# A change to a kernel

A Trainium2 kernel in raw Bass. Each change is traced through the code before it is run; then its result is given, and at the end why.

## The inputs

From the reference program:

~~~python
D_MODEL = 1024
BATCH = 1
SEQ = 1024
DEPTH = 1
N_META = 16
D_CONV = D_MODEL
CONV_WIDTH = 31
HG_HEADS = 8
HG_DK = 128
HG_DV = D_MODEL // HG_HEADS
D_HK = HG_HEADS * HG_DK
D_HV = HG_HEADS * HG_DV
CHUNK = 64
EPS = 1e-6
SPLIT_SIZES = (D_CONV, D_CONV, D_CONV, D_HK, D_HK, D_HV, D_HV, D_MODEL, D_MODEL)
D_IN = D_CONV * 3 + D_HK * 2 + D_HV * 2 + D_MODEL * 2
_first_inputs = first_inputs
_narrow_inputs = first_inputs
LEFT_CHUNKS = 8
BAND = (LEFT_CHUNKS + 1) * CHUNK
ATT_HEAD_DIM = 64
ATT_HEADS = D_MODEL // 128
ATT_WIDTH = ATT_HEADS * ATT_HEAD_DIM
REL_CLIP = 128
CONV_CH = D_MODEL // 4
CONV_K = 3
SG_WIDTH = D_MODEL // 4
SG_GROUPS = 4
SG_GROUP_DIM = SG_WIDTH // SG_GROUPS
SG_BLOCK = 128
GROUP_DIM = 64
MIX_WIDTH = ATT_WIDTH + CONV_CH + SG_WIDTH
N_GROUPS = MIX_WIDTH // GROUP_DIM
IN_WIDTH = 3 * ATT_WIDTH + 3 * CONV_CH + 2 * SG_WIDTH
D_FF = 4 * D_MODEL
_first_inputs_2 = second_inputs
_narrow_inputs_2 = second_inputs
D_MIX = D_MODEL
OFF_Q = 0
def setup_inputs(seed=0):
    out = dict(first_inputs(seed))
    for name, value in second_inputs(seed + 1).items():
        if name != "x":
            out[name + "_2"] = value
    for name, value in third_inputs(seed + 2).items():
        if name != "x":
            out[name + "_3"] = value
    return out
def setup_inputs(seed=0):
    import zlib
    import numpy as np
    out = dict(_drawn_inputs(seed))
    spreads = {}
    factors = {'rel_bias_2': 2.765}
    for name, (base, spread) in spreads.items():
        noise = np.random.default_rng([zlib.crc32(name.encode()), seed]).standard_normal(out[name].shape)
        drawn = base * np.exp(spread * noise) if base else spread * noise
        out[name] = __import__('jax').numpy.asarray(drawn.astype(out[name].dtype))
    for name, factor in factors.items():
        out[name] = (out[name] * factor).astype(out[name].dtype)
    return out
~~~

## The kernel

This version passes the check below. Parts that the changes do not touch are left out, as marked.

~~~python
from contextlib import ExitStack
import numpy as np
import concourse.bass as bass
from concourse import mybir
F = mybir.dt.float32
FR = mybir.dt.float32r
I32 = mybir.dt.int32
ACT = mybir.ActivationFunctionType
ALU = mybir.AluOpType
AX = mybir.AxisListType.X
P = 128
D_MODEL = 1024
T = 1024
KT = 8
META = 16
TM = T + META
TAPS = 31
HIST = TAPS - 1
EPS = 1e-6
LN_EPS = 1e-5
HALVES = (64, 32, 16, 8, 4, 2, 1)
ALPHA = 2.0 ** 0.25
NEG = -1e30
BAND = 640
VECS = {}
# ... lines 26 to 32 left out
NVEC = _n
CONSTS = {}
# ... lines 35 to 40 left out
NCONST = _n
class Lane:
    def __init__(self, eng, sem):
        self.eng, self.sem, self.count, self.seen = eng, sem, 0, {}
    def after(self, *tokens):
        for t in tokens:
            if t is None:
                continue
            if isinstance(t, list):
                self.after(*t)
                continue
            sem, value = t
            if self.seen.get(id(sem), 0) < value:
                self.eng.wait_ge(sem, value)
                self.seen[id(sem)] = value
        return self.eng
    def mark(self, instruction):
        self.count += 1
        instruction.then_inc(self.sem, 1)
        return (self.sem, self.count)
class Port:
    def __init__(self, lane, sem):
        self.lane, self.sem, self.count = lane, sem, 0
    def start(self, out, in_, *tokens):
        if self.count:
            self.lane.after((self.sem, self.count))
        self.lane.after(*tokens)
        self.count += 16
        self.lane.eng.dma_start(out, in_).then_inc(self.sem, 16)
        return (self.sem, self.count)
class Slot:
    def __init__(self, ap):
        self.ap, self.free = ap, []
class Ring:
    def __init__(self, slots):
        self.slots, self.n = slots, 0
    def take(self):
        s = self.slots[self.n % len(self.slots)]
        self.n += 1
        return s
def program(nc, A, stage=99):
    ctx = ExitStack()
    def sem(name):
        return ctx.enter_context(nc.semaphore(name))
    PE = Lane(nc.tensor, sem("pe_done"))
    VE = Lane(nc.vector, sem("dve_done"))
    SE = Lane(nc.scalar, sem("act_done"))
    GP = Lane(nc.gpsimd, sem("pool_done"))
    SP = Lane(nc.sync, sem("sp_done"))
    def sb(name, shape, dt=F, scope=ctx):
        return scope.enter_context(nc.sbuf_tensor(name, shape, dt))
# ... lines 92 to 98 left out
    psum = ctx.enter_context(nc.psum_tensor("psum", [P, 8, 512], F))
    def V(name, i=0, n=1):
        return vec[:, VECS[name][0] + i:VECS[name][0] + i + n]
    def C(name, parts=P):
        a, w = CONSTS[name]
        return cst[0:parts, a:a + w]
    ident, ones = C("ident"), C("ones")
    selA8 = C("selA8").rearrange("p (h m) -> p h m", h=8)
    selB8 = C("selB8", 8).rearrange("p (h m) -> p h m", h=8)
    selA4 = C("selA4").rearrange("p (t m) -> p t m", t=4)
    selB4 = C("selB4", 8).rearrange("p (t m) -> p t m", t=4)
    pairs = Ring([Slot(psum[:, 0:2, :]), Slot(psum[:, 2:4, :])])
    small = Slot(psum[:, 4, :])
    aux = Ring([Slot(psum[:, 5, :]), Slot(psum[:, 6, :]), Slot(psum[:, 7, :])])
    load_port = Ring([Port(SP, sem(f"ld{i}")) for i in range(4)])
    store_port = Ring([Port(SP, sem(f"st{i}")) for i in range(4)])
    w_port = [Port(SP, sem(f"wt{i}")) for i in range(2)]
    stores = []
    def load(out, in_, *tokens):
        return load_port.take().start(out, in_, *tokens)
    def store(out, in_, *tokens):
        t = store_port.take().start(out, in_, *tokens)
        stores.append(t)
        return t
    def act(out, in_, func, *tokens, **kw):
        return SE.mark(SE.after(*tokens).activation(out, in_, func, **kw))
    def tt(out, a, b, op, *tokens, lane=None):
        lane = lane or VE
        return lane.mark(lane.after(*tokens).tensor_tensor(out, a, b, op))
    def ts(out, a, s1, s2, op0, op1, *tokens):
        if s2 is None:
            return VE.mark(VE.after(*tokens).tensor_scalar(out, a, s1, None, op0))
        return VE.mark(VE.after(*tokens).tensor_scalar(out, a, s1, s2, op0, op1))
    def stt(out, a, s, b, op0, op1, *tokens):
        return VE.mark(VE.after(*tokens).scalar_tensor_tensor(out, a, s, b, op0, op1))
    def copy(out, in_, *tokens):
        return VE.mark(VE.after(*tokens).tensor_copy(out, in_))
    def recip(out, in_, *tokens):
        return VE.mark(VE.after(*tokens).reciprocal(out, in_))
    def zero(out, value, *tokens):
        return VE.mark(VE.after(*tokens).memset(out, value))
    def fp(ap):
        return ap.bitcast(F)
    jobs = []
    def pump(n=1):
        for _ in range(n):
            if not jobs:
                return
            try:
                next(jobs[0])
            except StopIteration:
                jobs.pop(0)
    def drain_jobs():
        while jobs:
            pump()
    def finish(job):
        while job in jobs:
            pump()
    NSLAB = A["wts"].shape[0]
    raw_free = [[], []]
# ... lines 159 to 161 left out
    def w_fetch(i):
        if i < NSLAB and i not in raw_got:
            raw_got[i] = w_port[i % 2].start(raw[:, i % 2, :], A["wts"][i], raw_free[i % 2])
    def w_split(i):
        if i < NSLAB and i not in w_got:
            w_fetch(i)
            s = i % 2
            a = act(wh[:, s, :], raw[:, s, :], ACT.Copy, raw_got[i], w_free[s])
            b = tt(wl[:, s, :], raw[:, s, :], fp(wh[:, s, :]), ALU.subtract, a, w_free[s], lane=GP)
            raw_free[s] = [a, b]
            w_got[i] = [a, b]
    slab_no = [0]
    def next_slab():
        i = slab_no[0]
        slab_no[0] += 1
        w_split(i)
        w_fetch(i + 1)
        w_split(i + 1)
        w_fetch(i + 2)
        return i
    h_ready = [[] for _ in range(KT)]
    h_free = [[] for _ in range(KT)]
    def three(i, k):
        s = i % 2
        a, b = wh[:, s, k * 128:(k + 1) * 128], wl[:, s, k * 128:(k + 1) * 128]
        return a, b
    def gemm_fm(meta=False, last=False, src=None, ready=None, nk=KT, koff=0, slab=None, base=0):
        own = slab is None
        i = next_slab() if own else slab
        srch, srcl = src or (hh, hl)
        ready = h_ready if ready is None else ready
        off = META if src is None else 0
        pr = pairs.take()
        PE.after(w_got[i], pr.free)
        if meta:
            PE.after(small.free)
        frees = []
        for k in range(nk):
            PE.after(ready[k])
            a, b = three(i, k + base)
            n = 0
            for w, x in ((a, srch), (b, srch), (a, srcl)):
                first, final = k == 0 and n == 0, k == nk - 1 and n == 2
                for j in range(2):
                    ins = nc.tensor.matmul(pr.ap[:, j, :], w, x[:, k, off + j * 512:off + (j + 1) * 512],
                                           start=first, stop=final)
                if meta:
                    ins = nc.tensor.matmul(small.ap[:, 0:META], w, x[:, k, 0:META], start=first, stop=final)
                n += 1
            if last and k < nk - 1:
                frees.append([PE.mark(ins)])
            if k < nk - 1:
                pump()
        done = PE.mark(ins)
        frees.append([done])
        if own:
            w_free[i % 2] = [done]
        if last:
            for k in range(nk):
                h_free[k] = frees[k]
        pump()
        return pr, done, i
    def gemm_tm(meta=False, last=False):
        i = next_slab()
        pr = pairs.take()
        PE.after(w_got[i], pr.free, *h_ready)
        if meta:
            PE.after(small.free)
        tiles = [(pr.ap[:, t // 4, (t % 4) * 128:(t % 4) * 128 + 128], META + t * 128, 128) for t in range(8)]
        if meta:
            tiles.append((small.ap[0:META, 128:256], 0, META))
        for n, (out, c0, w) in enumerate(tiles):
            for k in range(KT):
                a, b = three(i, k)
                for q, (x, y) in enumerate(((hh, a), (hh, b), (hl, a))):
                    ins = nc.tensor.matmul(out, x[:, k, c0:c0 + w], y, start=(k == 0 and q == 0),
                                           stop=(k == KT - 1 and q == 2))
            if n < 8:
                pump()
        done = PE.mark(ins)
        w_free[i % 2] = [done]
        if last:
            for k in range(KT):
                h_free[k] = [done]
        return pr, done
    def put_h(k, src, *tokens, c0=META, n=T):
        a = act(hh[:, k, c0:c0 + n], src, ACT.Copy, *tokens, h_free[k])
        b = tt(hl[:, k, c0:c0 + n], src, fp(hh[:, k, c0:c0 + n]), ALU.subtract, a, *tokens)
        return [a, b]
    t_vec = load(vec[:, :], A["vec"])
    t_cst = load(cst[:, :], A["cst"])
    for ln in (PE, VE, SE, GP):
        ln.after(t_vec, t_cst)
    def flat(ap):
        return ap.rearrange("p a b -> p (a b)")
    O = B0 = sb("B0", [P, KT, T])
    s0 = ExitStack()
    X0 = sb("X0", [P, KT, TM], F, s0)
    sq0 = sb("sq0", [P, 2, TM], F, s0)
    R0 = sb("R0", [P, TM], F, s0)
    def sums(tiles, sqs, width, lhs=ones, square=True, rows=P, meta=False, tag=None):
        pr = pairs.take()
        PE.after(pr.free)
        if meta:
            PE.after(small.free)
        n = len(tiles)
        for t, (ap, toks) in enumerate(tiles):
            if square:
                q = sqs.take()
                a = act(q.ap[:, 0:width], ap, ACT.Square, toks, q.free)
                src = q.ap
            else:
                a, src = toks, ap
            PE.after(a)
            l = lhs(t) if callable(lhs) else lhs
            off = META if meta else 0
            for j in range(2):
                ins = nc.tensor.matmul(pr.ap[0:rows, j, :], l, src[:, off + j * 512:off + (j + 1) * 512],
                                       start=(t == 0), stop=(t == n - 1))
            if meta:
                ins = nc.tensor.matmul(small.ap[0:rows, 0:META], l, src[:, 0:META],
                                       start=(t == 0), stop=(t == n - 1))
            d = PE.mark(ins)
            if square:
                q.free = [d]
        return pr, d
    tx = [load(X0[:, k, :], A["xin"][k]) for k in range(KT)]
    sqr = Ring([Slot(sq0[:, i, :]) for i in range(2)])
    pr, d = sums([(X0[:, k, :], tx[k]) for k in range(KT)], sqr, TM, meta=True)
    a = act(R0[:, META:TM], flat(pr.ap), ACT.Sqrt, d, scale=1.0 / 1024, bias=EPS)
    b = act(R0[:, 0:META], small.ap[:, 0:META], ACT.Sqrt, d, scale=1.0 / 1024, bias=EPS)
    pr.free, small.free = [a], [b]
    r = recip(R0[:, :], R0[:, :], a, b)
    for k in range(KT):
        c = stt(X0[:, k, :], X0[:, k, :], V("norm_g", k), R0[:, :], ALU.mult, ALU.mult, r, tx[k], d)
# ... lines 297 to 313 left out
    lbv = sb("lbv", [P, 4, 8], F, s1)
    t_mask = load(flat(masks[:, :, :]), A["masks"], s0_done)
    z1 = zero(rmask[:, :], 1.0, s0_done)
    z2 = zero(rmask[:, META:TM].rearrange("p (c t) -> p c t", c=8)[:, :, 0:1], 0.0, z1)
    mx = tt(lbv[:, 0, :], V("lb0", 0, 8), V("lb1", 0, 8), ALU.max, s0_done)
    l0 = tt(lbv[:, 1, :], V("lb0", 0, 8), lbv[:, 0, :], ALU.subtract, mx)
    l1 = tt(lbv[:, 2, :], V("lb1", 0, 8), lbv[:, 0, :], ALU.subtract, mx)
    e0 = act(lbv[:, 1, :], lbv[:, 1, :], ACT.Exp, l0)
    e1 = act(lbv[:, 2, :], lbv[:, 2, :], ACT.Exp, l1)
    l2 = tt(lbv[:, 0, :], lbv[:, 1, :], lbv[:, 2, :], ALU.add, e0, e1)
    l3 = recip(lbv[:, 0, :], lbv[:, 0, :], l2)
    l4 = tt(lbv[:, 1, :], lbv[:, 1, :], lbv[:, 0, :], ALU.mult, l3)
    l5 = ts(lbv[:, 2, :], lbv[:, 1, :], -1.0, 1.0, ALU.mult, ALU.add, l4)
    lb_ready = [l4, l5]
    LB = lbv[:, 1, :]
    OML = lbv[:, 2, :]
    wk = Ring([Slot(work[:, i, :]) for i in range(4)])
    Aslot, kdslot, sslot = Slot(Ab), Slot(kdT), Slot(Sb)
    hd_free = [[], []]
    o_ready = [None] * 8
    A4 = lambda ap: ap.rearrange("p (c t) -> p c t", c=8)
    def half(ap, hs):
        v = ap.rearrange("p (n b) -> p n b", b=2 * hs)
        return v[:, :, 0:hs], v[:, :, hs:2 * hs]
    def hgrn(h, s, tf, tq, tv):
        f, kk, q, v = fb[:, s, :], kb[:, s, :], qb[:, s, :], vb[:, s, :]
        a = ts(f, f, OML[:, h:h + 1], LB[:, h:h + 1], ALU.mult, ALU.add, tf, lb_ready)
        tk = ts(kk, f, -1.0, 1.0, ALU.mult, ALU.add, a, hd_free[s])
        a = ts(f, f, 2.0 ** -63, None, ALU.max, None, a, tk)
        yield
        a = act(f, f, ACT.Ln, a)
        w = wk.take()
        cum = w.ap
        tb = VE.mark(VE.after(a, z2, w.free).tensor_tensor_scan(cum, rmask[:, :], f, 0.0, ALU.mult, ALU.add))
        tb = copy(f, cum, tb)
        w.free = [tb]
        yield
        bx, kx = f[:, META:TM], kk[:, META:TM]
        lastb = A4(bx)[:, :, 127:128]
        te1 = act(ebl[:, s, 0:1], f[:, META - 1:META], ACT.Exp, tb, hd_free[s])
        te2 = act(ebl[:, s, 1:9], lastb.rearrange("p c o -> p (c o)"), ACT.Exp, tb, hd_free[s])
        w = wk.take()
        c1 = tt(A4(w.ap[:, META:TM]), lastb.to_broadcast([P, 8, 128]), A4(bx), ALU.subtract, tb, w.free)
        c2 = tt(w.ap[:, 0:META], f[:, META - 1:META].to_broadcast([P, META]), f[:, 0:META], ALU.subtract,
                tb, w.free)
        e = act(w.ap, w.ap, ACT.Exp, c1, c2)
        kd = tt(w.ap, w.ap, kk, ALU.mult, e, tk)
        yield
        yield
        kfree = []
        for half_ in range(2):
            x = aux.take()
            PE.after(kd, x.free)
            for c in range(4):
                ins = nc.tensor.transpose(x.ap[:, c * 128:(c + 1) * 128],
                                          w.ap[:, META + (4 * half_ + c) * 128:META + (4 * half_ + c + 1) * 128],
                                          ident)
            d = PE.mark(ins)
            g = act(kdT[:, half_ * 512:(half_ + 1) * 512], x.ap, ACT.Copy, d, kdslot.free)
            x.free = [g]
            kfree.append(g)
            yield
        x = aux.take()
        PE.after(x.free)
        d = PE.mark(nc.tensor.transpose(x.ap[0:META, 0:128], w.ap[:, 0:META], ident))
        w.free = [d]
        gm = act(kdm[:, :], x.ap[0:META, 0:128], ACT.Copy, d, kdslot.free)
        x.free = [gm]
        yield
        x = aux.take()
        PE.after(x.free, gm, tv)
        d = PE.mark(nc.tensor.matmul(x.ap[:, 0:128], kdm[:, :], vm[:, s, :], start=True, stop=True))
        ss = copy(Sb[:, 0:128], x.ap[:, 0:128], d, sslot.free)
        x.free = [ss]
        yield
        for g in range(2):
            x = aux.take()
            PE.after(x.free, kfree[g])
            n = 4 if g == 0 else 3
            for c in range(4 * g, 4 * g + n):
                ins = nc.tensor.matmul(x.ap[:, (c % 4) * 128:(c % 4 + 1) * 128], kdT[:, c * 128:(c + 1) * 128],
# ... lines 395 to 402 left out
        kdslot.free = [d]
# ... lines 404 to 470 left out
        w2.free = [d]
        Aslot.free, sslot.free = [d], [d]
# ... lines 473 to 480 left out
        pr.free, small.free = [a], [b]
        tf = [a, b]
        pr, d, _ = gemm_fm()
        tq = act(qb[:, s, :], flat(pr.ap), ACT.Silu, d, hd_free[s])
        pr.free = [tq]
# ... lines 486 to 488 left out
        pr.free, small.free = [a], [b]
# ... lines 490 to 493 left out
    GR = nc.dram_tensor("keep_gr", [KT, P, T], F, kind="Internal").ap()
    GC = nc.dram_tensor("keep_gc", [KT, P, T], F, kind="Internal").ap()
    SZ = nc.dram_tensor("keep_sz", [KT, P, T], F, kind="Internal").ap()
    gr_kept, gc_kept, sz_kept = [None] * 8, [None] * 8, [None] * 8
    def gate_out(buf, dram, m, func):
        pr, d, _ = gemm_fm()
        a = act(buf.ap, flat(pr.ap), func, d, buf.free)
        pr.free = [a]
        t = store(dram[m], buf.ap, a)
        buf.free = [t]
        return t
    gbuf = Ring([Slot(qb[:, 0, :]), Slot(vb[:, 0, :])])
    for g in gbuf.slots:
        g.free = [hd_free[0]]
# ... lines 508 to 521 left out
        q.free = [s1_done]
    pr, d = sums([(O[:, h, :], [o_ready[h]]) for h in range(8)], tr, T, lhs=lambda h: selA8[:, h, :], rows=8)
    a = act(R8[:, :], flat(pr.ap[0:8, :, :]), ACT.Sqrt, d, s1_done, scale=1.0 / 128, bias=EPS)
    pr.free = [a]
# ... lines 526 to 530 left out
        q.free = [za, s1_done]
# ... lines 532 to 537 left out
        pr.free, small.free = [a], [b]
# ... lines 539 to 541 left out
        pr.free, small.free = [a2], [b2]
        t = tt(u.ap[:, HIST - META:], u.ap[:, HIST - META:], w.ap, ALU.mult, a, b, a2, b2)
        w.free = [t]
# ... lines 545 to 547 left out
        u.free = [c]
# ... lines 549 to 552 left out
        pr.free = [a]
# ... lines 554 to 561 left out
        q.free = [t]
        o_ready[m] = t
        sz_kept[m] = gate_out(tr.take(), SZ, m, ACT.Silu)
    def conv_norm():
# ... lines 566 to 593 left out
        R = sg[:, 0, 0:T]
        for j in range(2):
            a = act(R[:, j * 512:(j + 1) * 512], xs[j].ap, ACT.Sqrt, d, sgs[0].free, scale=1.0 / 1024, bias=EPS)
            xs[j].free = [a]
        r = recip(R, R, a)
        yield
        for k in range(8):
            q = tr.take()
            ld = load(q.ap, SZ[k], sz_kept[k], q.free)
            t = tt(Cb[:, k, :], Cb[:, k, :], R, ALU.mult, r, c_ready[k])
            a = act(Cb[:, k, :], Cb[:, k, :], ACT.Silu, t, scale=V("ln_g", k), bias=V("ln_b", k))
            t = tt(Cb[:, k, :], Cb[:, k, :], q.ap, ALU.mult, a, ld)
            q.free = [t]
            c_ready[k] = t
            yield
    jobs.append(conv_norm())
    gb = Ring([Slot(av[:, 0, 0:T]), Slot(av[:, 1, 0:T])])
    gb.slots[0].free, gb.slots[1].free = avs[0].free, avs[1].free
    for m in range(8):
        pr, d, _ = gemm_fm(last=(m == 7))
        buf = gb.take()
        a = act(buf.ap, flat(pr.ap), ACT.Sigmoid, d, buf.free)
        pr.free = [a]
        gc_kept[m] = store(GC[m], buf.ap, a)
        buf.free = [gc_kept[m]]
# ... lines 619 to 621 left out
    M = Cb
    m_ready = [None] * 8
    split_c = [list(t) for t in h_ready]
    gl = Ring([Slot(tmp[:, i, :]) for i in range(3)])
    for a_, b_ in zip(gl.slots, tr.slots):
        a_.free = b_.free
    def fetch(dram, m, kept):
        q = gl.take()
        return q, load(q.ap, dram[m], kept, q.free)
    nxt = fetch(GC, 0, gc_kept[0])
    for m in range(8):
# ... lines 633 to 637 left out
        pr.free, q.free = [t], [t]
# ... lines 639 to 649 left out
        pr.free = [t]
        t = tt(M[:, m, :], M[:, m, :], q.ap, ALU.add, t, m_ready[m])
        q.free = [t]
# ... lines 653 to 655 left out
    class Stats:
        def __init__(self, ring):
            self.banks = [aux.take(), aux.take()]
            self.ring, self.n, self.wait = ring, 0, None
        def add(self, ap, *tokens):
            q = self.ring.take()
            a = act(q.ap, ap, ACT.Square, q.free, *tokens)
            self.flush()
            self.wait = (q, a)
        def flush(self):
# ... lines 666 to 672 left out
            for j in range(2):
                ins = nc.tensor.matmul(self.banks[j].ap, ones, q.ap[:, j * 512:(j + 1) * 512],
                                       start=(self.n == 0), stop=(self.n == 7))
            self.d = PE.mark(ins)
            q.free = [self.d]
            self.n += 1
        def inverse_root(self, R, eps, *tokens):
            self.flush()
            out = []
            for j in range(2):
                r = R[:, j * 512:(j + 1) * 512]
                a = act(r, self.banks[j].ap, ACT.Sqrt, self.d, *tokens, scale=1.0 / 1024, bias=eps)
                self.banks[j].free = [a]
                out.append(recip(r, r, a))
            return out
    X = O
    x_ready = [None] * 8
    st = Stats(Ring([Slot(sg[:, i, 0:T]) for i in range(2)]))
    for q in st.ring.slots:
        q.free = [sgs[0].free, sgs[1].free, c_ready]
    def fetch_x(m):
        q = gl.take()
        return q, load(q.ap, A["xin"][m][:, META:TM], q.free)
    nxt = fetch_x(0)
    for m in range(8):
# ... lines 698 to 702 left out
        pr.free, q.free = [t], [t]
        x_ready[m] = t
        st.add(X[:, m, :], t)
    R = av[:, 0, 0:T]
    r = st.inverse_root(R, EPS, gc_kept)
    st = Stats(st.ring)
    for k in range(8):
        x_ready[k] = stt(X[:, k, :], X[:, k, :], V("final_g", k), R, ALU.mult, ALU.mult, r, x_ready[k])
        st.add(X[:, k, :], x_ready[k])
    if stage == 2:
        for k in range(8):
            store(A["dbg"][k], X[:, k, :], x_ready[k])
        SP.after(*stores)
        return
    XS = nc.dram_tensor("keep_x", [KT, P, T], F, kind="Internal").ap()
    R2 = av[:, 1, 0:T]
    r = st.inverse_root(R2, EPS, gc_kept)
    nr = Ring([Slot(sg[:, 0, 0:T]), Slot(sg[:, 1, 0:T])])
    for q, w in zip(nr.slots, st.ring.slots):
        q.free = w.free
    xs_kept = [None] * 8
    def normed(q, k, name, R, r):
        t = stt(q.ap, X[:, k, :], V(name, k), R, ALU.mult, ALU.mult, r, x_ready[k], q.free)
        h_ready[k] = put_h(k, q.ap, t)
        q.free = list(h_ready[k])
    for k in range(8):
        xs_kept[k] = store(XS[k], X[:, k, :], x_ready[k])
        normed(nr.take(), k, "mix_g", R2, r)
    old = [xs_kept, nr.slots[0].free, nr.slots[1].free, x_ready, r]
    s3.close()
    s2.close()
    aux.slots.append(small)
    s4 = ExitStack()
    qa = sb("qa", [P, 2, T], F, s4)
    ka = sb("ka", [P, 2, T], F, s4)
    va = sb("va", [P, 2, T], F, s4)
    oa = sb("oa", [P, 8, 128], F, s4)
    bias = sb("bias", [P, 2, BAND], F, s4)
    pp = sb("pp", [P, 3, BAND], F, s4)
    pt = sb("pt", [P, 2, BAND], F, s4)
    st2 = sb("st2", [P, 4, 8], F, s4)
    ss2 = sb("ss2", [P, 8], F, s4)
    osq = sb("osq", [P, 8, 64], F, s4)
    zb = sb("zb", [P, T + 2], F, s4)
    gt = sb("gt", [P, 2, T], F, s4)
    vg = sb("vg", [P, 8, 256], F, s4)
    sgw = sb("sgw", [P, 4, 128], F, s4)
    sgc = sb("sgc", [P, 3, 256], F, s4)
    bst = sb("bst", [P, 8, 6], F, s4)
    bag = sb("bag", [P, 8, 2], F, s4)
    R8b = qa[0:8, 0, :]
    MX = B0
    t_sgw = load(flat(sgw[:, :, :]), A["sgw"], old)
    t_sgc = load(flat(sgc[:, :, :]), A["sgc"], old)
    t_ws = tt(sgw[:, :, :], sgw[:, :, :], C("tri").rearrange("p (o t) -> p o t", o=1).to_broadcast([P, 4, 128]),
              ALU.mult, t_sgw)
    zz = zero(zb[:, 0:2], 0.0, old)
    bias_r = Ring([Slot(bias[:, i, :]) for i in range(2)])
    pp_r = Ring([Slot(pp[:, i, :]) for i in range(3)])
    pt_r = Ring([Slot(pt[:, i, :]) for i in range(2)])
    for q in bias_r.slots + pp_r.slots + pt_r.slots:
        q.free = [old]
    S = Slot(psum[:, 4:6, :])
    PT = Slot(psum[:, 6:8, :])
    S.free = [small.free, aux.slots[0].free]
    PT.free = [aux.slots[1].free, aux.slots[2].free]
    qkv_free = [[old], [old]]
    oa_free = [old]
    mx_ready = [None] * 8
    def attention(j, s, tq, tk, tv):
        nonlocal oa_free
        items = [(hh_, i) for hh_ in range(2) for i in range(8)]
        got = {}
        bt = {}
        tb = None
        for n in range(len(items) + 3):
            if n < len(items):
                hh_, i = items[n]
                if i == 0:
                    bq = bias_r.take()
                    bt[hh_] = (bq, load(bq.ap, A["bias"][2 * j + hh_], bq.free))
                bq, tb = bt[hh_]
                nk = min(BAND, 128 * (i + 1))
                k0 = 128 * (i + 1) - nk
                lo = 64 * hh_
                PE.after(S.free, tq, tk)
                sp = flat(S.ap)
                for a0 in range(0, nk, 512):
                    w_ = min(512, nk - a0)
                    ins = nc.tensor.matmul(sp[:, a0:a0 + w_], qa[lo:lo + 64, s, i * 128:(i + 1) * 128],
                                           ka[lo:lo + 64, s, k0 + a0:k0 + a0 + w_], start=True, stop=True)
                d = PE.mark(ins)
                p = pp_r.take()
                c = n % 4
                mx_, nm, rs, ri = (st2[:, c, z:z + 1] for z in range(4))
                t = VE.mark(VE.after(d, tb, p.free).tensor_tensor_reduce(
                    p.ap[:, 0:nk], sp[:, 0:nk], bq.ap[:, BAND - nk:BAND], 1.0, -3.0e38, ALU.add, ALU.max, mx_))
                S.free = [t]
                if i == 7:
                    bq.free = [t]
                t = ts(nm, mx_, -1.0, None, ALU.mult, None, t)
                e = act(p.ap[:, 0:nk], p.ap[:, 0:nk], ACT.Exp, t, bias=nm, accum_out=rs)
                t = recip(ri, rs, e)
                got[n] = [p, nk, k0, ri, e, t, hh_, i]
            m = n - 2
            if 0 <= m < len(items):
                p, nk, k0, ri, e, t, hh_, i = got[m]
                PE.after(PT.free, e)
                px = flat(PT.ap)
                for b_ in range(nk // 128):
                    ins = nc.tensor.transpose(px[:, b_ * 128:(b_ + 1) * 128], p.ap[:, b_ * 128:(b_ + 1) * 128], ident)
                d = PE.mark(ins)
                q = pt_r.take()
                ev = act(q.ap[:, 0:nk], px[:, 0:nk], ACT.Copy, d, q.free)
                p.free = [d]
                PT.free = [ev]
                got[m].append((q, ev))
            m = n - 3
            if 0 <= m < len(items):
                p, nk, k0, ri, e, t, hh_, i, (q, ev) = got.pop(m)
                out = flat(PT.ap)[:, 896:960]
                PE.after(ev, tv, PT.free)
                for b_ in range(nk // 128):
                    kt = k0 // 128 + b_
                    ins = nc.tensor.matmul(out, q.ap[:, b_ * 128:(b_ + 1) * 128],
                                           va[:, s, kt * 128 + 64 * hh_:kt * 128 + 64 * hh_ + 64],
                                           start=(b_ == 0), stop=(b_ == nk // 128 - 1))
                d = PE.mark(ins)
                q.free = [d]
                o = ts(oa[:, i, 64 * hh_:64 * hh_ + 64], out, ri, None, ALU.mult, None, d, t, oa_free)
                PT.free = [o, ev]
                if i == 7:
                    oh = oa[:, :, 64 * hh_:64 * hh_ + 64]
                    t = tt(osq[:, :, :], oh, oh, ALU.mult, o)
                    t = VE.mark(VE.after(t).tensor_reduce(ss2[:, :], osq[:, :, :], AX, ALU.add))
                    a = act(ss2[:, :], ss2[:, :], ACT.Sqrt, t, scale=1.0 / 64, bias=EPS)
                    t = recip(ss2[:, :], ss2[:, :], a)
                    tn = tt(oh, oh, ss2[:, :].rearrange("p (t o) -> p t o", o=1).to_broadcast([P, 8, 64]),
                            ALU.mult, t)
            yield
            if n % 2:
                yield
        qkv_free[s] = [d]
        yield
        PE.after(S.free, tn)
        sp = flat(S.ap)
        for i in range(8):
            ins = nc.tensor.transpose(sp[:, i * 128:(i + 1) * 128], oa[:, i, :], ident)
        d = PE.mark(ins)
        oa_free = [d]
        t = act(MX[:, j, :], sp, ACT.Copy, d, xs_kept[j], scale=V("gg2", j))
        S.free = [t]
        mx_ready[j] = t
    prev = None
    for j in range(4):
        s = j % 2
        pr, d, _ = gemm_fm()
        tq = act(qa[:, s, :], flat(pr.ap), ACT.Copy, d, qkv_free[s], scale=0.125)
        pr.free = [tq]
        pr, d, _ = gemm_fm()
        tk = act(ka[:, s, :], flat(pr.ap), ACT.Copy, d, qkv_free[s])
        pr.free = [tk]
        pr, d = gemm_tm()
        tv = act(va[:, s, :], flat(pr.ap), ACT.Copy, d, qkv_free[s])
        pr.free = [tv]
        if prev is not None:
            finish(prev)
        prev = attention(j, s, tq, tk, tv)
        jobs.append(prev)
    gr_ = Ring([Slot(gt[:, i, :]) for i in range(2)])
    for q in gr_.slots:
        q.free = [old]
    zfree = [zz]
    for m in range(2):
        pr, d, _ = gemm_fm()
        a = act(zb[:, 2:], flat(pr.ap), ACT.Copy, d, zfree)
        pr.free = [a]
        pr, d, _ = gemm_fm()
        z = tt(zb[:, 2:], zb[:, 2:], flat(pr.ap), ALU.mult, d, a)
        pr.free = [z]
        pr, d, _ = gemm_fm()
        q = gr_.take()
        b = act(q.ap, flat(pr.ap), ACT.Copy, d, q.free)
        pr.free = [b]
        y = MX[:, 4 + m, :]
        c = ts(y, zb[:, 0:T], V("cw2", m), None, ALU.mult, None, z, xs_kept[4 + m])
        for w_ in (1, 2):
            c = stt(y, zb[:, w_:w_ + T], V("cw2", 2 * w_ + m), y, ALU.mult, ALU.add, c)
        zfree = [c]
        c = tt(y, y, q.ap, ALU.mult, c, b)
        q.free = [c]
        mx_ready[4 + m] = c
    for m in range(2):
        pr, d, _ = gemm_fm()
        a = act(MX[:, 6 + m, :], flat(pr.ap), ACT.Gelu, d, xs_kept[6 + m])
        pr.free = [a]
        mx_ready[6 + m] = a
    for m in range(2):
        pr, d = gemm_tm(last=(m == 1))
        a = act(vg[:, :, 128 * m:128 * (m + 1)], flat(pr.ap).rearrange("p (t c) -> p t c", t=8), ACT.Gelu, d, old)
        pr.free = [a]
    for i in range(8):
        t = VE.mark(VE.after(a, old).bn_stats(bst[:, i, :], vg[:, i, :]))
    for i in range(8):
        t2 = VE.mark(VE.after(t).bn_aggr(bag[:, i, :], bst[:, i, :]))
    b = act(bag[:, :, 1:2], bag[:, :, 1:2], ACT.Sqrt, t2, scale=1.0, bias=EPS)
    r = recip(bag[:, :, 1:2], bag[:, :, 1:2], b)
    for i in range(8):
        t = ts(vg[:, i, :], vg[:, i, :], bag[:, i, 0:1], bag[:, i, 1:2], ALU.subtract, ALU.mult, r)
    t = tt(vg[:, :, :], vg[:, :, :], sgc[:, 0:1, :].to_broadcast([P, 8, 256]), ALU.mult, t, t_sgc)
    tvg = tt(vg[:, :, :], vg[:, :, :], sgc[:, 1:2, :].to_broadcast([P, 8, 256]), ALU.add, t)
    finish(prev)
    aux2 = Ring([Slot(psum[:, i, :]) for i in range(4, 8)])
    for n, q in enumerate(aux2.slots):
        q.free = [S.free if n < 2 else PT.free]
    for m in range(2):
        for g in range(2):
            x = aux2.take()
            PE.after(x.free, tvg, t_ws)
            for b_ in range(4):
                for w_ in range(2):
                    ins = nc.tensor.matmul(x.ap[64 * w_:64 * w_ + 64, b_ * 128:(b_ + 1) * 128],
                                           vg[:, 4 * g + b_, (2 * m + w_) * 64:(2 * m + w_ + 1) * 64],
                                           sgw[:, 2 * m + w_, :], start=True, stop=True)
            d = PE.mark(ins)
            q = gr_.take()
            u = q.ap[:, 0:512].rearrange("p (b t) -> p b t", b=4)
            t = tt(u, x.ap.rearrange("p (b t) -> p b t", b=4),
                   sgc[:, 2:3, m * 128:(m + 1) * 128].to_broadcast([P, 4, 128]), ALU.add, d, q.free, t_sgc)
            x.free = [t]
            y = MX[:, 6 + m, g * 512:(g + 1) * 512]
            t = tt(y, y, q.ap[:, 0:512], ALU.mult, t, mx_ready[6 + m])
            q.free = [t]
        mx_ready[6 + m] = t
    pr, d = sums([(MX[:, 4 + k, :], [mx_ready[4 + k]]) for k in range(4)], gr_, T,
                 lhs=lambda k: selA4[:, k, :], rows=8)
    a = act(R8b[:, :], flat(pr.ap[0:8, :, :]), ACT.Sqrt, d, qkv_free, scale=1.0 / 64, bias=EPS)
    pr.free = [a]
    r = recip(R8b[:, :], R8b[:, :], a)
    for k in range(4):
        for g in range(2):
            x = aux2.take()
            d = PE.mark(PE.after(x.free, r).matmul(x.ap, selB4[:, k, :], R8b[:, g * 512:(g + 1) * 512],
                                                   start=True, stop=True))
            y = MX[:, 4 + k, g * 512:(g + 1) * 512]
            t = stt(y, y, V("gg2", 4 + k), x.ap, ALU.mult, ALU.mult, d, mx_ready[4 + k])
            x.free = [t]
        mx_ready[4 + k] = t
    for k in range(8):
        h_ready[k] = put_h(k, MX[:, k, :], mx_ready[k])
    split_m = [list(t) for t in h_ready]
    mix_done = [tvg, d, t, mx_ready, split_m, qkv_free, oa_free]
    s4.close()
    aux = aux2
    s5 = ExitStack()
    hdh = sb("hdh", [P, 4, T], FR, s5)
# ... lines 959 to 961 left out
    mean5 = sb("mean5", [P, T], F, s5)[:, :]
    sqr = Ring([Slot(t5[:, i, :]) for i in range(3)])
    tr = Ring([Slot(t5[:, 3 + i, :]) for i in range(3)])
    for q in sqr.slots + tr.slots:
        q.free = [mix_done]
    hd_free4 = [[mix_done] for _ in range(4)]
    hd_ready = [None] * 4
    def fetch_xs(m):
        q = tr.take()
        return q, load(q.ap, XS[m], q.free)
    st = Stats(sqr)
    nxt = fetch_xs(0)
    for m in range(8):
# ... lines 975 to 979 left out
        pr.free, q.free = [t], [t]
        x_ready[m] = t
        st.add(X[:, m, :], t)
    r = st.inverse_root(R5, EPS, mix_done)
    for k in range(8):
        normed(tr.take(), k, "mlp_g2", R5, r)
    def mlp(after_last):
        for g in range(8):
            for k in range(4):
                pr, d, _ = gemm_fm(last=(g == 7 and k == 3))
                q = tr.take()
                a = act(q.ap, flat(pr.ap), ACT.Relu, d, q.free)
                pr.free = [a]
                t = tt(q.ap, q.ap, q.ap, ALU.mult, a)
                a = act(hdh[:, k, :], q.ap, ACT.Copy, t, hd_free4[k])
                b = tt(hdl[:, k, :], q.ap, fp(hdh[:, k, :]), ALU.subtract, a)
                q.free = [b]
                hd_ready[k] = [a, b]
            for m2 in range(4):
                i = next_slab()
                for w_ in range(2):
                    m = 2 * m2 + w_
                    pr, d, _ = gemm_fm(src=(hdh, hdl), ready=hd_ready, nk=4, slab=i, base=4 * w_)
                    x_ready[m] = tt(X[:, m, :], X[:, m, :], flat(pr.ap), ALU.add, d, x_ready[m], *h_ready)
                    pr.free = [x_ready[m]]
# ... lines 1005 to 1009 left out
    st = Stats(sqr)
    mlp(lambda m: st.add(X[:, m, :], x_ready[m]))
    r = st.inverse_root(R5, EPS, *h_ready)
    for k in range(8):
        x_ready[k] = stt(X[:, k, :], X[:, k, :], V("fin_g2", k), R5, ALU.mult, ALU.mult, r, x_ready[k])
# ... lines 1015 to 1022 left out
    split3 = [list(t) for t in h_ready]
    b2_done = [x_ready, split3, hd_free4, r, [q.free for q in tr.slots + sqr.slots]]
    s5.close()
    s6 = ExitStack()
# ... lines 1027 to 1045 left out
    Y = B0
    t_wp = load(flat(wp[:, :, :]), A["w_pool"], b2_done)
    z1 = zero(pre[:, :, 0:3], 0.0, b2_done)
    z2 = zero(v3[:, :, :, 128:129], 1.0, b2_done)
    z3 = zero(shf, 0.0, b2_done)
    z4 = zero(C3[:, 0, :], 0.0, b2_done)
    i_, f_, a_, u_, w_ = row[:, 0, :], row[:, 1, :], pb[0:4, 0, :], pb[0:4, 1, :], h3[0:4, :]
    pr, d, _ = gemm_fm()
    g1 = act(i_, flat(pr.ap[0:4, :, :]), ACT.Copy, d, b2_done)
    g2 = act(f_, flat(pr.ap[32:36, :, :]), ACT.Copy, d, b2_done)
    pr.free = [g1, g2]
    t = ts(i_, i_, V("b_i")[0:4, :], None, ALU.add, None, g1)
    ti = t
    t = ts(f_, f_, V("b_f")[0:4, :], None, ALU.add, None, g2)
    a = act(a_, f_, ACT.Abs, t)
    a = act(a_, a_, ACT.Exp, a, scale=-1.0)
    a = act(a_, a_, ACT.Ln, a, bias=1.0)
    t = ts(f_, f_, 0.0, None, ALU.min, None, t, a)
    t = tt(f_, f_, a_, ALU.subtract, t)
    t1 = zero(w_, 1.0, b2_done)
    t1 = zero(w_.rearrange("p (c t) -> p c t", c=8)[:, :, 0:1], 0.0, t1)
    ta = VE.mark(VE.after(t, t1).tensor_tensor_scan(a_, w_, f_, 0.0, ALU.mult, ALU.add))
# ... lines 1068 to 1086 left out
        ins = nc.tensor.transpose(x.ap[:, 64 + 4 * c:68 + 4 * c], w_[:, c * 128:(c + 1) * 128], ident[0:4, 0:4])
# ... lines 1088 to 1090 left out
    x.free = [t_eT]
# ... lines 1092 to 1095 left out
    y_ready = [None] * 8
    def conv4(src, dst, m, free, dfree, scale=None):
        c = ts(dst, src[:, 0:T], V("cw3", m), None, ALU.mult, None, *free, *dfree)
        for w in range(1, 4):
            c = stt(dst, src[:, w:w + T], V("cw3", 8 * w + m), dst, ALU.mult, ALU.add, c)
        a = act(dst, dst, ACT.Silu, c)
        return c, a
    def mlstm(h, s, tq, tk, tv, to):
        nonlocal Pm_free, kd_free, C_free, h3_free
        q, k, v, o = q3[:, s, :], k3[:, s, :], v3[:, s, :, :], o3[:, s, :]
# ... lines 1106 to 1215 left out
        tq = out[0]
        tk = ts(k3[:, s, :], k3[:, s, :], 128.0 ** -0.5, None, ALU.mult, None, out[1])
        pr, d = gemm_tm()
        tv = act(v3[:, s, :, 0:128], flat(pr.ap).rearrange("p (t c) -> p t c", t=8), ACT.Copy, d, hd3_free[s], z2)
        pr.free = [tv]
        pr, d, _ = gemm_fm()
        to = act(o3[:, s, :], flat(pr.ap), ACT.Sigmoid, d, hd3_free[s])
        pr.free = [to]
# ... lines 1224 to 1229 left out
        q.free = [t_uT, t_eT]
# ... lines 1231 to 1234 left out
        pr.free = [t0]
# ... lines 1236 to 1249 left out
        q.free = [t4, t5_]
# ... lines 1251 to 1276 left out
        q.free = [mix_done]
    hd_free4 = [[mix_done] for _ in range(4)]
    class Sums:
        def __init__(self):
            self.banks = [aux.take(), aux.take()]
            self.n = 0
        def add(self, ap, *tokens):
            if self.n == 0:
                PE.after(self.banks[0].free, self.banks[1].free)
            PE.after(*tokens)
            for j in range(2):
                ins = nc.tensor.matmul(self.banks[j].ap, ones, ap[:, j * 512:(j + 1) * 512],
                                       start=(self.n == 0), stop=(self.n == 7))
            self.n += 1
            self.d = PE.mark(ins)
# ... lines 1292 to 1315 left out
        pr.free, q.free = [x_ready[m]], [x_ready[m]]
# ... lines 1317 to 1320 left out
    def split_x(k):
        h_ready[k] = put_h(k, X[:, k, :], x_ready[k])
        x_ready[k] = ts(X[:, k, :], X[:, k, :], ALPHA, None, ALU.mult, None, h_ready[k])
# ... lines 1324 to 1326 left out
    def summed(m):
        pend.append(m)
        if len(pend) > 1:
            k = pend.pop(0)
            sm2.add(X[:, k, :], x_ready[k])
# ... lines 1332 to 1336 left out
    def cut(w, cols):
        return [w[:, c:c + 128].reshape(8, 128, 128).transpose(1, 0, 2).reshape(128, 1024) for c in cols]
    def mlp(up, down):
        out = []
        for g in range(8):
            out += cut(up, [512 * g + 128 * k for k in range(4)])
            d = down[512 * g:512 * (g + 1)].reshape(4, 128, 4, 2, 128).transpose(2, 1, 3, 0, 4)
            out += [d[m].reshape(128, 1024) for m in range(4)]
        return out
# ... lines 1346 to 1376 left out
    def put(name, a):
        c0, w = CONSTS[name]
        cst[:a.shape[0], c0:c0 + w] = a.reshape(a.shape[0], -1)
# ... lines 1380 to 1406 left out
    def put(name, a):
        c0, w = VECS[name]
        v[:, c0:c0 + w] = a.reshape(w, 128).T
# ... lines 1410 to 1437 left out
    bias = I["rel_bias_2"][0][:, rel]
# ... lines 1439 to 1455 left out
_INS = ("xin", "wts", "vec", "cst", "masks", "bias", "sgw", "sgc", "w_pool")
def kernel(**inputs):
# ... lines 1458 to 1461 left out
    arrays, A = {}, {}
    for name in _INS:
        a = np.ascontiguousarray(laid[name])
        arrays["in_" + name] = a
        A[name] = nc.dram_tensor("in_" + name, a.shape, F, kind="ExternalInput").ap()
    A["out"] = nc.dram_tensor("out_y", [KT, P, T], F, kind="ExternalOutput").ap()
# ... lines 1468 to 1472 left out
~~~

## The check

Each version is built for the chip and then run in the instruction-level simulator with its race detector on. The run must end, and the outputs must be finite and agree with the reference within bounds. A version can fail by a data race, a semaphore race, a deadlock, NaN or inf, wrong values, a read of memory that it has not written, or a refusal by the build. The simulator fills memory that was never written with NaN and refuses most reads of bytes that still belong to an earlier tile.

## Change 1, to the kernel above

~~~diff
--- before.py
+++ after.py
@@ -742,6 +742,7 @@
     pt = sb("pt", [P, 2, BAND], F, s4)
     st2 = sb("st2", [P, 4, 8], F, s4)
     ss2 = sb("ss2", [P, 8], F, s4)
+    rsum = sb("rsum", [P, 2, 8], F, s4)
     osq = sb("osq", [P, 8, 64], F, s4)
     zb = sb("zb", [P, T + 2], F, s4)
     gt = sb("gt", [P, 2, T], F, s4)
@@ -763,9 +764,9 @@
     for q in bias_r.slots + pp_r.slots + pt_r.slots:
         q.free = [old]
     S = Slot(psum[:, 4:6, :])
-    PT = Slot(psum[:, 6:8, :])
-    S.free = [small.free, aux.slots[0].free]
-    PT.free = [aux.slots[1].free, aux.slots[2].free]
+    TL, PT, OUT = Slot(psum[:, 5, 0:128]), Slot(psum[:, 6, :]), Slot(psum[:, 7, :])
+    S.free = TL.free = [small.free, aux.slots[0].free]
+    PT.free, OUT.free = aux.slots[1].free, aux.slots[2].free
     qkv_free = [[old], [old]]
     oa_free = [old]
     mx_ready = [None] * 8
@@ -774,84 +775,97 @@
         items = [(hh_, i) for hh_ in range(2) for i in range(8)]
         got = {}
         bt = {}
-        tb = None
+        tn = qkv_free[s]
         for n in range(len(items) + 3):
-            if n < len(items):
-                hh_, i = items[n]
-                if i == 0:
-                    bq = bias_r.take()
-                    bt[hh_] = (bq, load(bq.ap, A["bias"][2 * j + hh_], bq.free))
-                bq, tb = bt[hh_]
-                nk = min(BAND, 128 * (i + 1))
-                k0 = 128 * (i + 1) - nk
-                lo = 64 * hh_
-                PE.after(S.free, tq, tk)
-                sp = flat(S.ap)
-                for a0 in range(0, nk, 512):
-                    w_ = min(512, nk - a0)
-                    ins = nc.tensor.matmul(sp[:, a0:a0 + w_], qa[lo:lo + 64, s, i * 128:(i + 1) * 128],
-                                           ka[lo:lo + 64, s, k0 + a0:k0 + a0 + w_], start=True, stop=True)
-                d = PE.mark(ins)
-                p = pp_r.take()
-                c = n % 4
-                mx_, nm, rs, ri = (st2[:, c, z:z + 1] for z in range(4))
-                t = VE.mark(VE.after(d, tb, p.free).tensor_tensor_reduce(
-                    p.ap[:, 0:nk], sp[:, 0:nk], bq.ap[:, BAND - nk:BAND], 1.0, -3.0e38, ALU.add, ALU.max, mx_))
-                S.free = [t]
-                if i == 7:
-                    bq.free = [t]
-                t = ts(nm, mx_, -1.0, None, ALU.mult, None, t)
-                e = act(p.ap[:, 0:nk], p.ap[:, 0:nk], ACT.Exp, t, bias=nm, accum_out=rs)
-                t = recip(ri, rs, e)
-                got[n] = [p, nk, k0, ri, e, t, hh_, i]
-            m = n - 2
-            if 0 <= m < len(items):
-                p, nk, k0, ri, e, t, hh_, i = got[m]
-                PE.after(PT.free, e)
-                px = flat(PT.ap)
-                for b_ in range(nk // 128):
-                    ins = nc.tensor.transpose(px[:, b_ * 128:(b_ + 1) * 128], p.ap[:, b_ * 128:(b_ + 1) * 128], ident)
-                d = PE.mark(ins)
-                q = pt_r.take()
-                ev = act(q.ap[:, 0:nk], px[:, 0:nk], ACT.Copy, d, q.free)
-                p.free = [d]
-                PT.free = [ev]
-                got[m].append((q, ev))
             m = n - 3
-            if 0 <= m < len(items):
-                p, nk, k0, ri, e, t, hh_, i, (q, ev) = got.pop(m)
-                out = flat(PT.ap)[:, 896:960]
-                PE.after(ev, tv, PT.free)
+            if m >= 0:
+                p, nk, k0, e, hh_, i, q, ev = got.pop(m)
+                out = OUT.ap[:, 64 * i:64 * i + 64]
+                PE.after(ev, tv, OUT.free)
                 for b_ in range(nk // 128):
                     kt = k0 // 128 + b_
                     ins = nc.tensor.matmul(out, q.ap[:, b_ * 128:(b_ + 1) * 128],
                                            va[:, s, kt * 128 + 64 * hh_:kt * 128 + 64 * hh_ + 64],
                                            start=(b_ == 0), stop=(b_ == nk // 128 - 1))
+                dv = PE.mark(ins)
+                q.free = [dv]
+            if n < len(items):
+                hh2, i2 = items[n]
+                if i2 == 0:
+                    bq = bias_r.take()
+                    bt[hh2] = (bq, load(bq.ap, A["bias"][2 * j + hh2], bq.free))
+                bq, tb = bt[hh2]
+                nk2 = min(BAND, 128 * (i2 + 1))
+                k2 = 128 * (i2 + 1) - nk2
+                lo = 64 * hh2
+                PE.after(S.free, tq, tk)
+                sp = flat(S.ap)
+                if nk2 > 512:
+                    PE.after(TL.free)
+                for a0 in range(0, nk2, 512):
+                    w_ = min(512, nk2 - a0)
+                    ins = nc.tensor.matmul(sp[:, a0:a0 + w_], qa[lo:lo + 64, s, i2 * 128:(i2 + 1) * 128],
+                                           ka[lo:lo + 64, s, k2 + a0:k2 + a0 + w_], start=True, stop=True)
+                ds = PE.mark(ins)
+            if n < len(items):
+                p2 = pp_r.take()
+                c = n % 4
+                mx_, nm2 = (st2[:, c, z:z + 1] for z in range(2))
+                rs = rsum[:, hh2, i2:i2 + 1]
+                t = VE.mark(VE.after(ds, tb, p2.free).tensor_tensor_reduce(
+                    p2.ap[:, 0:nk2], sp[:, 0:nk2], bq.ap[:, BAND - nk2:BAND], 1.0, -3.0e38, ALU.add, ALU.max, mx_))
+                S.free = [t]
+                if nk2 > 512:
+                    TL.free = [t]
+                if i2 == 7:
+                    bq.free = [t]
+                t = ts(nm2, mx_, -1.0, None, ALU.mult, None, t)
+                got[n] = [p2, nk2, k2, None, hh2, i2]
+            yield
+            if 0 <= n - 2 < len(items):
+                g = got[n - 2]
+                p3, nk3 = g[0], g[1]
+                q3_ = pt_r.take()
+                ev3 = []
+                PE.after(g[3], PT.free)
+                if nk3 > 512:
+                    d = PE.mark(PE.after(TL.free).transpose(TL.ap, p3.ap[:, 512:640], ident))
+                    TL.free = [act(q3_.ap[:, 512:640], TL.ap, ACT.Copy, d, q3_.free)]
+                    ev3 += TL.free
+                w3 = min(512, nk3)
+                for b_ in range(w3 // 128):
+                    ins = nc.tensor.transpose(PT.ap[:, b_ * 128:(b_ + 1) * 128], p3.ap[:, b_ * 128:(b_ + 1) * 128],
+                                              ident)
                 d = PE.mark(ins)
-                q.free = [d]
-                o = ts(oa[:, i, 64 * hh_:64 * hh_ + 64], out, ri, None, ALU.mult, None, d, t, oa_free)
-                PT.free = [o, ev]
-                if i == 7:
-                    oh = oa[:, :, 64 * hh_:64 * hh_ + 64]
-                    t = tt(osq[:, :, :], oh, oh, ALU.mult, o)
-                    t = VE.mark(VE.after(t).tensor_reduce(ss2[:, :], osq[:, :, :], AX, ALU.add))
-                    a = act(ss2[:, :], ss2[:, :], ACT.Sqrt, t, scale=1.0 / 64, bias=EPS)
-                    t = recip(ss2[:, :], ss2[:, :], a)
-                    tn = tt(oh, oh, ss2[:, :].rearrange("p (t o) -> p t o", o=1).to_broadcast([P, 8, 64]),
-                            ALU.mult, t)
-            yield
-            if n % 2:
+                PT.free = [act(q3_.ap[:, 0:w3], PT.ap[:, 0:w3], ACT.Copy, d, q3_.free)]
+                p3.free = [d]
+                g += [q3_, ev3 + PT.free]
+            if n < len(items):
+                got[n][3] = act(p2.ap[:, 0:nk2], p2.ap[:, 0:nk2], ACT.Exp, t, tn, bias=nm2, accum_out=rs)
+            if m >= 0 and i == 7:
+                oh = oa[:, :, 64 * hh_:64 * hh_ + 64]
+                r = recip(rsum[:, hh_, :], rsum[:, hh_, :], e)
+                wide = lambda ap: ap.rearrange("p (t o) -> p t o", o=1).to_broadcast([P, 8, 64])
+                o = tt(oh, OUT.ap.rearrange("p (t c) -> p t c", t=8), wide(rsum[:, hh_, :]), ALU.mult, dv, r, oa_free)
+                OUT.free = [o]
+                t = tt(osq[:, :, :], oh, oh, ALU.mult, o)
+                t = VE.mark(VE.after(t).tensor_reduce(ss2[:, :], osq[:, :, :], AX, ALU.add))
+                a = act(ss2[:, :], ss2[:, :], ACT.Sqrt, t, scale=1.0 / 64, bias=EPS)
+                t = recip(ss2[:, :], ss2[:, :], a)
+                tn = tt(oh, oh, wide(ss2[:, :]), ALU.mult, t)
+            if n in (5, 9, 13):
                 yield
+        d = dv
         qkv_free[s] = [d]
         yield
-        PE.after(S.free, tn)
+        PE.after(S.free, TL.free, tn)
         sp = flat(S.ap)
         for i in range(8):
             ins = nc.tensor.transpose(sp[:, i * 128:(i + 1) * 128], oa[:, i, :], ident)
         d = PE.mark(ins)
         oa_free = [d]
         t = act(MX[:, j, :], sp, ACT.Copy, d, xs_kept[j], scale=V("gg2", j))
-        S.free = [t]
+        S.free = TL.free = [t]
         mx_ready[j] = t
     prev = None
     for j in range(4):
@@ -914,7 +928,7 @@
     finish(prev)
     aux2 = Ring([Slot(psum[:, i, :]) for i in range(4, 8)])
     for n, q in enumerate(aux2.slots):
-        q.free = [S.free if n < 2 else PT.free]
+        q.free = [S.free, TL.free, PT.free, OUT.free]
     for m in range(2):
         for g in range(2):
             x = aux2.take()
~~~

### Trace

1. Hunks in diff order.
 - `rsum = sb("rsum", [P, 2, 8], F, s4)`: a new 64 B per partition in scope s4.
 - `S` stays on banks 4-5. New `TL` is bank 5 columns 0:128, `PT` shrinks to bank 6, `OUT` is bank 7. The initial frees are redistributed.
 - `attention` body: AV matmuls move to the head of a trip, and scores write bank 4 (and `TL` when nk2 is 640). A yield follows, then transposes of item n-2 into `TL`/`PT`, then the exp of item n with sums into `rsum`. One normalisation per head half reads `OUT`. `st2` keeps two of its four columns. There are fewer yields.
 - Tail of `attention`: waits and frees now include `TL`.
 - `aux2` frees: every slot gets all four frees.

2. Space. Growth is 64 B, and part of the persistent allocations is left out, so the total cannot be formed. The listed s4 tensors sum to 74,664 B before the change, and nothing printed shows 64 B missing.

3. First writer of `rsum`. `rs = rsum[:, hh2, i2:i2 + 1]` is written by the exp's `accum_out`, just as `st2` was. Could that write precede the end of the earlier owners of those bytes? The exp waits `t`, a VE token issued after `tensor_tensor_reduce` waited `p2.free`, which is `[old]` on first use. The write follows `old`.

4. Initial frees. When s4 opens, `aux.slots` is banks 5, 6, 7, then `small` (bank 4). `S.free = TL.free = [small.free, aux.slots[0].free]` covers banks 4 and 5; `PT.free` takes slot 1 (bank 6), `OUT.free` slot 2 (bank 7). The shared list object is only rebound, never extended: `ev3 += TL.free` extends `ev3`.

5. Record layout. `got[n] = [p2, nk2, k2, None, hh2, i2]`. Trip n+2 appends `[q3_, ev3 + PT.free]`, making eight entries; trip n+3 pops `p, nk, k0, e, hh_, i, q, ev`. Entry 3 is filled at the end of trip n and first read as `g[3]` in trip n+2. No None is waited on where a token is needed. `PT.free` is already the new list when concatenated.

6. Trips by hand.
 - n=0: bias load; nk2=128; scores into bank 4; reduce; `ts`; exp.
 - n=2: transposes item 0 into bank 6.
 - n=3: AV for item 0 goes to `OUT` columns 0:64, waiting on `ev` from n=2.
 - n=4: nk2=640; PE waits `S.free` and `TL.free`, writes bank 4 and bank 5 columns 0:128.
 - n=6: scores for item 6 fill both; the reduce sets `S.free` and `TL.free`. After the yield, the `TL` transpose of item 4 waits that reduce; its ACT copy becomes `TL.free`.
 - n=7: scores wait that copy.
 - n=8: nk2=128 touches bank 4 only, while item 6 is transposed into `TL` after the copy of n=7.
 - n=18: only AV for item 15 and the final normalisation.

7. Can two engines meet in a bank? Bank 4: PE scores against the VE reduce, closed by `S.free`. Bank 5: reduce, `TL` transpose, `TL` copy and next scores form the chain just traced. Bank 6: `PE.after(g[3], PT.free)`. Bank 7: VE reads only after `dv` of i=7, and the other half's first AV, at n=11, waits `OUT.free = [o]` set at the end of n=10. The tail writes all of banks 4-5 after `PE.after(S.free, TL.free, tn)`. The Trainium skill makes sharing a bank by two engines a hardware error even at different columns; here each bank has one user at a time.

8. Eight accumulation groups now share bank 7. Does group i's `start=True` destroy groups 0..i-1? The Trainium skill states in its PSUM page that `first_mm` clears the written bits over the bank and leaves the data. Group i issues its one to five matmuls without another group opening in bank 7 between them; each is finished before the next starts. Finished groups receive no further matmul, so their values stand until `o` reads all 512 columns.

9. Removed waits. Gone are the per-item `recip(ri, rs, e)` and `o = ts(...)`, which made VE wait for ACT at every item. What then protects `nm2`, rewritten at item n with c=n%4 after the exp of item n-4 read it? VE's reduce at n waits `p2.free`; the `pp` ring has three slots, so this is the PE token of the transposes of item n-3. Those transposes waited the exp of item n-3, later on ACT than that of item n-4. The chain ACT to PE to VE closes it. At an attention boundary it holds: 16 items keep c aligned, and the slot's previous user is still three items back.

10. Other rings. `pt` has two slots: item n-2 takes the one used by item n-4, whose AV ran at trip n-1 and set `q.free=[dv]`; both copies wait it. `p3.free=[d]` uses the later `d`, after the `TL` transpose on the same PE queue; MATMULs complete in program order.

11. `rsum` reuse. At i=7 `recip(rsum[:, hh_, :], ..., e)` waits the last of eight exps, and ACT is strict FIFO on one counter. At n=10 row 0 is consumed while exps since n=8 write row 1. The following attention's first exp waits a `t` counted on VE after the preceding attention's `o`, because `finish(prev)` drains that generator first. Row 0 is not overwritten early.

12. `tn` moves into the exp's wait. It starts as `qkv_free[s]` and changes at the end of n=10, after the exp of n=10 was emitted; the sqrt it depends on is emitted too. Every wait names a token emitted earlier in program text, so no cycle of waits arises, including across yields where `gemm_fm` emits into banks 0-3.

13. The new wide multiply. `o = tt(oh, OUT.ap..., wide(rsum...))` has one PSUM input, one SBUF broadcast input and an SBUF output, all starting at partition 0, shape [128, 8, 64]. That is legal for VectorE, which may take one PSUM tensor input. It waits `dv`, `r` and `oa_free`, so `oa` is not overwritten before the last transposes. `osq` and `ss2` are chained on `o`, later on VE than their old readers. The sum for tile i sits in column i, matching `OUT` columns 64i.

14. Ends. `qkv_free[s] = [dv]` follows all reads of `qa`, `ka`, `va` on PE. The `aux2` slots wait all four frees. Yields number 23, and `finish` takes any remainder.

15. Weighing. No fault was met. The riskiest access is the `TL` transpose into bank 5, shared with the wide score tile; it is closed by `PE.after(TL.free)` with `TL.free` rebound by both the reduce and the copy. Next is the loss of the per-item VE wait, closed through `p2.free`. Left-out lines do not bear on either. The forecast is a pass.

Verdict before the run: it passes the check (chance of passing: 90 in 100).

### Result

The version failed with a data race.

~~~text
PsumBankConflict: PSUM bank conflict (core 0): Activation READ(psum) and the earlier PE WRITE(psum) both use PSUM bank 4, partitions 0-31, and nothing orders them: the earlier instruction is PE instruction #8148 and engine Activation is only synchronized with PE instructions through #8144.
Prior Instruction I-12878 :  PE Matmult out=[dt.float32@psum_set+2432:[[4096, 128], [1, 128]]] in=[dt.float32@cst_set:[[2160, 128], [1, 128]], dt.float32@oa_set+384:[[1024, 128], [1, 128]]] start_tensor_calc=True stop_tensor_calc=True is_transpose=True tile_size=(128, 128) tile_position=(0, 0) 
Current Instruction I-12884 : ACT Activation wait:S[pe_done]>=435 out=[dt.float32@B0_set:[[8192, 128], [1, 1024]]] in=[dt.float32@psum_set+2048:[[4096, 128], [1, 1024]], 0, dt.float32@vec_set+326:[[424, 128], [1, 1]], 0] func=ActivationFunctionType.Copy  update:S[act_done]++1
~~~

## Trying a fix

The Activation is the tail's copy `t = act(MX[:, j, :], sp, ...)`; the PE write, `oa_set+384` to `psum_set+2432`, is its transpose i=3, #8148. The eight transposes are #8145 to #8152, so #8144 is the last matmul of `gemm_tm`. That function calls `pump()` at n=7 before `done = PE.mark(ins)`. The pumped tail takes count 435 for its `d`; `done` then takes 436, but its increment sits on #8144. The semaphore reaches 435 there, eight transposes early. Two `gemm_fm` and one `gemm_tm` give 24 pumps. The change cut the yields from 29 to 23, so the 24th resumption is the tail; before, it emitted nothing. Marks must be taken in issue order: mark the last tile before its pump. Changing the yields would only move the collision. `gemm_fm` already marks first.

~~~diff
--- before.py
+++ after.py
@@ -237,7 +237,8 @@
                     ins = nc.tensor.matmul(out, x[:, k, c0:c0 + w], y, start=(k == 0 and q == 0),
                                            stop=(k == KT - 1 and q == 2))
+            if n == len(tiles) - 1:
+                done = PE.mark(ins)
             if n < 8:
                 pump()
-        done = PE.mark(ins)
         w_free[i % 2] = [done]
         if last:
~~~

`done` now takes 435 on #8144 and the tail's `d` takes 436 on #8152, so the copy waits for all eight transposes. With `meta` the ninth tile is marked as before. Pump places, instruction order and space stay the same. Readers of `done` no longer wait for pumped PE work; a left-out line that leaned on that wait, or a second race behind this one, is the remaining risk. The printed readers wait for their own frees, so a pass is likely. Chance of passing: 89 in 100.

The patched version passed the check.

The run confirms that taking the mark before the last pump removes the conflict; the patched version was not run on a chip. The patch cures the fault and gives up no pump and no part of the change. Every caller of `gemm_tm` gets the mend, and no other printed place needs it. "Changing the yields would only move the collision" says too much: with 29 yields the same pump met an empty segment, so other yields could also have hidden it.

## Why change 1 failed

The deciding rule comes from the code: `mark` hands out counts in the order of its calls, while the semaphore rises in the order in which the marked instructions complete. A wait on a token's count covers its instruction when no higher count sits on a marked instruction that completes earlier. Here 436 sat on #8144, so the wait for 435 did not cover #8152, while the wait for 436 still covered #8144.

Before the change the same two lines of `gemm_tm` stood in the kernel. What protected them in the attention loop was that pump 24 ran only the `if n % 2: yield` of n=15, which makes no PE mark.

A chip would be harmed: the Trainium skill says that a PE write and a ScalarE read in one bank and quadrant collide, and that the reader mostly gets wrong data.

The trace in hindsight. Step 14 stopped short: "Yields number 23" is right, but it counted the yields and not the pumps, so it missed that the last pump meets the tail and leaves `finish` no remainder. Step 12 spoke only of "yields where `gemm_fm` emits into banks 0-3"; no step visited `gemm_tm`. Step 7 closed the tail with `PE.after(S.free, TL.free, tn)`, which orders the transposes behind earlier users, and took it for granted that token `d` means the eighth transpose is done. Its "here each bank has one user at a time" is therefore false for bank 4, and so is the "No fault was met" of step 15.

The protection of the attention loop in the original kernel hung on the number of yields and could be counted from the printed code. Step 12's claim about deadlock still holds; it says nothing on whether a token's count covers its instruction.

To carry over. When a change alters the yields of a generator pumped between an instruction and its later mark, count pumps against yields and check whether the pumped segment itself marks on that engine. Marks taken in the order in which an in-order engine's instructions are emitted make every counted token cover its instruction. Where two are swapped, the later instruction holds the lower count, and a wait on that count can pass before it is done.
